# A change to a kernel

A Trainium2 kernel in raw Bass. Each change is traced through the code before it is run; then its result is given, and at the end why.

## The inputs

From the reference program:

~~~python
D_MODEL = 1024
BATCH = 1
SEQ = 256
DEPTH = 2
HEAD_DIM = 64
MOBA_HEADS = 8
MOBA_BLOCK = 256
MOBA_TOPK = 3
MOBA_Q_CHUNK = 32
SSM_D_INNER = D_MODEL
SSM_HEADDIM = 64
SSM_HEADS = SSM_D_INNER // SSM_HEADDIM
SSM_GROUPS = 4
SSM_STATE = 128
SSM_CONV = 4
SSM_CHUNK = 128
DT_MIN = 0.001
DT_MAX = 0.1
A_INIT_MAX = 16.0
DIL_HEADS = D_MODEL // HEAD_DIM
DIL_BRANCHES = ((128, 1), (512, 4), (2048, 16))
DIL_BLOCK = 128
REL_BUCKETS = 32
REL_MAX_DIST = 2048
REL_HEADS = max(MOBA_HEADS, DIL_HEADS)
FFN_DENSE = 2816
N_EXPERTS = 8
MOE_TOPK = 2
FFN_EXPERT = 3584
DEEPNORM_ALPHA = (2.0 * DEPTH) ** 0.25
DEEPNORM_BETA = (8.0 * DEPTH) ** -0.25
LN_EPS = 1e-5
RMS_EPS = 1e-5
N_EVEN = (DEPTH + 1) // 2
N_ODD = DEPTH // 2
MOBA_W = MOBA_HEADS * HEAD_DIM
SSM_BC = SSM_GROUPS * SSM_STATE
SSM_XBC = SSM_D_INNER + 2 * SSM_BC
EVEN_SPLITS = (MOBA_W, 2 * MOBA_W, 3 * MOBA_W, 3 * MOBA_W + SSM_D_INNER, 3 * MOBA_W + SSM_D_INNER + SSM_XBC)
EVEN_MIX = MOBA_W + SSM_D_INNER
~~~

The reference program's inputs, by name, type and shape:

~~~text
x: float32 [1, 256, 1024]
rel_bias: float32 [32, 16]
ln_mix_g: float32 [2, 1024]
ln_mix_b: float32 [2, 1024]
ln_ffn_g: float32 [2, 1024]
ln_ffn_b: float32 [2, 1024]
even_w_in: float32 [1, 1024, 4624]
even_conv_w: float32 [1, 4, 2048]
even_conv_b: float32 [1, 2048]
even_dt_bias: float32 [1, 16]
even_A_log: float32 [1, 16]
even_D: float32 [1, 16]
even_norm_g: float32 [1, 1024]
even_w_out: float32 [1, 1536, 1024]
ffn_w_in: float32 [1, 1024, 5632]
ffn_w_down: float32 [1, 2816, 1024]
odd_w_qkv: float32 [1, 1024, 3072]
odd_w_out: float32 [1, 1024, 1024]
moe_router: float32 [1, 1024, 8]
moe_w_in: float32 [1, 8, 1024, 7168]
moe_w_down: float32 [1, 8, 3584, 1024]
~~~

## The kernel

This version passes the check below. Parts that the changes do not touch are left out, as marked.

~~~python
import math
from contextlib import ExitStack, contextmanager
import numpy as np
import concourse.bass as bass
from concourse import mybir
F32 = mybir.dt.float32
F32R = mybir.dt.float32r
BF16 = mybir.dt.bfloat16
ALU = mybir.AluOpType
ACT = mybir.ActivationFunctionType
AX_X = mybir.AxisListType.X
P = 128
SEQ = 256
D = 1024
TT = SEQ // P
KC = D // P
HD = 64
EH = 8
OH = 16
SH = 16
SG = 4
CONV = 4
XBC_T = 16
FFN = 2816
NE = 8
FE = 3584
BUCKETS = 32
ALPHA = (2.0 * 2) ** 0.25
EPS = 1e-5
QSCALE = HD ** -0.5
MASKED = -1.0e30
RAW = 6
CUT = 3
UNIT = 2048
FFN_STEPS = FFN // 256
FE_STEPS = FE // 512
ROUNDS = SEQ // P
C_ID, C_UP, C_ONE, C_SU, C_JROW, C_REV, C_IDX, C_IDX8 = 0, 128, 256, 384, 512, 640, 768, 776
C_W = 784
# ... lines 40 to 62 left out
class Tally:
    def __init__(self, n=0):
        self.n = n
        self.loops = []
    def at(self, back=0):
        v = self.n - back
        for i, k in self.loops:
            v = i * k + v
        return v
    def up(self, k=1):
        self.n += k
        return self.at()
    def started(self, back=0):
        return bool(self.loops) or self.n - back > 0
@contextmanager
def rounds(eng, count, steps):
    first = {t: t.n for t in steps}
    with eng.Fori(0, count) as i:
        for t, k in steps.items():
            t.loops.append((i, k))
        yield i
    for t, k in steps.items():
        assert t.n - first[t] == k, (t.n - first[t], k)
        t.n = first[t] + k * count
        t.loops.pop()
def trunk(nc, x, rel_bias, ln_mix_g, ln_mix_b, ln_ffn_g, ln_ffn_b, even_w_in, even_conv_w,
# ... lines 89 to 91 left out
    with ExitStack() as ctx:
        def sb(name, shape, dt=F32):
            return ctx.enter_context(nc.sbuf_tensor(name, shape, dt))
        def sem(name):
            return ctx.enter_context(nc.semaphore(name))
# ... lines 97 to 104 left out
        con = sb("con", [P, C_W])
        zt = sb("zt", [P, 512], BF16)
        arena = sb("arena", [P, 17200])
        rel33 = sb("rel33", [BUCKETS + 1, OH])
# ... lines 109 to 123 left out
        l1 = sb("l1", [P, 8, TT])
        rot = sb("rot", [P, NE, 4])
        rtm = sb("rtm", [P, NE, 4])
        cj = sb("cj", [P, 1])
        def area(at, n, **kw):
            return arena[:, at:at + n]
        ident = con[:, C_ID:C_ID + P]
        upper = con[:, C_UP:C_UP + P]
# ... lines 132 to 136 left out
        PADW = SEQ + CONV - 1
# ... lines 138 to 175 left out
        ps = ctx.enter_context(nc.psum_tensor("ps", [P, 8, 512], F32))
        table = nc.dram_tensor("bias_by_distance", [2, OH, 512], F32, kind="Internal").ap()
# ... lines 178 to 220 left out
        ln_sd = sem("ln_sd")
        x_new = sem("x_new")
        dve_seq = sem("dve_seq")
        h_ps = sem("h_ps")
# ... lines 225 to 229 left out
        rt_ps = sem("rt_ps")
        rt_dve = sem("rt_dve")
        rt_act = sem("rt_act")
        pm_sb = sem("pm_sb")
# ... lines 234 to 237 left out
        pmT_sb = sem("pmT_sb")
        down_ps = sem("down_ps")
        yh = sem("yh")
        yl = sem("yl")
        sc_ps = sem("sc_ps")
        sc_add = sem("sc_add")
        zeroed = sem("zeroed")
        done = sem("done")
        EVEN = [("v", 1024), ("z", 1536), ("z", 2048), ("k", 512), ("q", 0),
                ("x", 2560), ("x", 3072), ("x", 3584), ("x", 4096)]
        ODD = [("k", 1024), ("k", 1536), ("q", 0), ("q", 512), ("v", 2048), ("v", 2560)]
        PIECES = {"v": 2, "z": 2, "k": 2, "q": 4, "x": 2}
        pieces = [PIECES[k] for k, _ in EVEN + ODD]
        pieces_by = [sum(pieces[:n + 1]) for n in range(len(pieces))]
        TRANSPOSED = "kqx"
        def groups(heads):
            return ([(0, list(range(h, h + 4))) for h in range(0, heads, 4)]
                    + [(1, list(range(h, h + 2))) for h in range(0, heads, 2)])
        TR_BANKS = [[4, 5, 6, 7], [4, 5, 6, 7, 4, 5], [4, 5, 6, 7], [4, 5, 6, 7], [0, 1, 2, 3], [0, 1, 2, 3]]
        TR_BEFORE = [sum(len(b) for b in TR_BANKS[:n]) for n in range(7)]
        OUT_BANKS = [0, 0, 4]
        block = ctx.enter_context(nc.Block())
        @block.sync
        def _(sp):
            unit = Tally()
            def load(src, chunks):
                slot = unit.n % RAW
                if unit.started(RAW - 1) and (unit.loops or unit.n >= RAW):
                    sp.wait_ge(lo_done, unit.at(RAW - 1))
                dst = raw[:, slot, :].rearrange("p (k n) -> p k n", k=chunks)
                sp.dma_start(dst, src).then_inc(raw_in[slot], 16)
                unit.up()
# ... lines 270 to 278 left out
            def ffn_in(c):
                load(f_in[:, :, bass.ds(c, 256)], KC)
                load(f_in[:, :, bass.ds(c + FFN, 256)], KC)
# ... lines 282 to 296 left out
            def up_block(e, c):
                for half in range(2):
                    load(e_in[:, bass.ds(e, 1), 4 * half:4 * half + 4, bass.ds(c, 512)]
                         .rearrange("p e k n -> p (e k) n"), 4)
            def down_block(e, k):
                for half in range(2):
                    load(e_dn[:, bass.ds(e, 1), bass.ds(k + 2 * half, 2), :]
                         .rearrange("p e k n -> p (e k) n"), 2)
            with rounds(sp, ROUNDS, {unit: 42 * NE}):
                with rounds(sp, NE, {unit: 42}) as e:
# ... lines 307 to 312 left out
                    down_block(e, 4 * (FE_STEPS - 1))
            sp.wait_ge(x_new, 4 * TT)
            sp.dma_start(out[0].rearrange("(t p) c -> p t c", p=P), xn[:, :, :]).then_inc(done, 16)
            sp.wait_ge(done, 16)
        @block.gpsimd
        def _(pool):
            def everywhere(src, n):
                return bass.AP(src.tensor, src.offset, [[0, P], [1, n]])
# ... lines 321 to 332 left out
            pool.memset(xp, 0.0).then_inc(set_up, 1)
            pool.memset(zt[:, :], 0.0).then_inc(set_up, 1)
            pool.wait_ge(tab_sb, 2)
            pool.dma_start(table.rearrange("l h s -> h l s"), tbs).then_inc(tab_out, 16)
# ... lines 337 to 347 left out
            for n, (g, b) in enumerate(((ln_ffn_g[0], ln_ffn_b[0]), (ln_mix_g[1], ln_mix_b[1]), (ln_ffn_g[1], ln_ffn_b[1]))):
                pool.wait_ge(x_new, TT * (n + 1))
                pool.dma_start(gb[:, 0, :], everywhere(g, D)).then_inc(par_in, 16)
                pool.dma_start(gb[:, 1, :], everywhere(b, D)).then_inc(par_in, 16)
        @block.scalar
        def _(act):
            unit = Tally()
            def hi():
                n = unit.n
                turn = 16 * (n // RAW + 1)
                for i, k in unit.loops:
                    turn = i * (16 * k // RAW) + turn
                act.wait_ge(raw_in[n % RAW], turn)
                if unit.loops or n >= CUT:
                    act.wait_ge(w_used, unit.at(CUT - 1))
                act.activation(w_hi[:, n % CUT, :], raw[:, n % RAW, :], ACT.Copy).then_inc(hi_done, 1)
                unit.up()
            def transposed_hi(n):
                dst = mT_hi if len(TR_BANKS[n]) == 6 else xT_hi
                for j, b in enumerate(TR_BANKS[n]):
                    act.wait_ge(tr_ps, TR_BEFORE[n] + j + 1)
                    act.activation(dst[:, 2 * j:2 * j + 2, :].rearrange("p c s -> p (c s)"), ps[:, b, :], ACT.Copy).then_inc(tr_hi, 1)
            def project_evac(n):
# ... lines 371 to 373 left out
                for b in range(2):
# ... lines 375 to 377 left out
                    elif kind == "v":
                        at = c0 - (1024 if even else 2048)
                        act.activation((v_e if even else v_o)[:, b, at:at + 512], src, ACT.Copy).then_inc(proj_sb, 1)
                    elif kind == "k":
                        at = (c0 - (512 if even else 1024)) // P + 2 * b
                        act.activation((kT_e if even else kT_o)[:, at:at + 2, :], src.rearrange("p (c s) -> p c s", c=2), ACT.Copy).then_inc(proj_sb, 1)
                    elif kind == "x":
                        at = (c0 - 2560) // P + 2 * b
                        act.activation(xp[:, at:at + 2, CONV - 1:], src.rearrange("p (c s) -> p c s", c=2), ACT.Copy).then_inc(proj_sb, 1)
                    else:
                        if b == 0:
# ... lines 389 to 394 left out
            def silu_conv(j):
                act.wait_ge(conv_raw, j + 1)
                act.activation(cv[:, 4 * j:4 * j + 4, :], cv[:, 4 * j:4 * j + 4, :], ACT.Silu).then_inc(conv_act, 1)
            p_count = Tally()
            def attention(heads, work, first):
                p = work[:, 0:1024].rearrange("p (b s) -> p b s", b=2)
                for g, (t, hs) in enumerate(groups(heads)):
                    act.wait_ge(neg_max, first + g + 1)
                    if g >= 2:
                        act.wait_ge(pT_ps, first + g - 1)
                    w = 512 // len(hs)
                    for m, h in enumerate(hs):
                        act.activation(p[:, g % 2, m * w:(m + 1) * w], ps[:, g % 2, m * w:(m + 1) * w], ACT.Exp,
                                       bias=rneg[:, g % 2, m:m + 1], scale=QSCALE,
                                       accum_out=rsum[:, t, h:h + 1]).then_inc(p_sb, 1)
            def norm_root(n):
                act.wait_ge(ln_var, n + 1)
                act.activation(rstd[:, :, 1], rstd[:, :, 0], ACT.Sqrt).then_inc(ln_sd, 1)
            transposed_hi(0)
            for n, (kind, _) in enumerate(EVEN):
                hi()
                hi()
                if n >= 1:
                    if n == 6:
                        act.wait_ge(set_up, 4)
                    project_evac(n - 1)
                if n >= 8:
                    silu_conv(n - 8)
            project_evac(len(EVEN) - 1)
            for j in range(1, 4):
                silu_conv(j)
            act.wait_ge(dt_dve, 1)
            act.activation(dts[:, 2, :], dts[:, 1, :], ACT.Exp).then_inc(dt_act, 1)
            act.activation(hpar[:, 1, :], hpar[:, 1, :], ACT.Exp).then_inc(dt_act, 1)
            act.wait_ge(dt_dve, 2)
            act.activation(dts[:, 4, :], dts[:, 3, :], ACT.Ln).then_inc(dt_act, 1)
            attention(EH, work_e, 0)
            for _ in range(CUT):
                hi()
            for b in range(4):
                act.wait_ge(xs_ps, b + 1)
                act.activation(xs[:, b // 2, 512 * (b % 2):512 * (b % 2) + 512], ps[:, b, :], ACT.Copy).then_inc(xs_sb, 1)
            for h in range(SH):
                act.wait_ge(seg_sb, 2 * h + 2)
                if h >= 2:
                    act.wait_ge(y_ps, h - 1)
                act.activation(decay[:, h % 2, :], tmpd[:, h % 2, :], ACT.Exp).then_inc(dec_sb, 1)
            act.wait_ge(dt_dve, 5)
            act.activation(gss[:, 1, :], gss[:, 0, :], ACT.Sqrt).then_inc(dt_act, 1)
            transposed_hi(1)
            for _ in range(3):
                hi()
            norm_root(0)
            hi()
            transposed_hi(2)
            h_c, a_c, t_c = Tally(), Tally(), Tally()
            def ffn_silu():
                act.wait_ge(h_ps, h_c.up())
                if a_c.started():
                    act.wait_ge(a_dve, a_c.at())
                a_c.up()
                act.activation(s_sb, ps[:, 4, :], ACT.Silu).then_inc(s_act, 1)
            def ffn_hi(first=False):
                act.wait_ge(a_dve, a_c.at())
                if not first:
                    act.wait_ge(w_used, unit.at(1))
                act.activation(aT_hi[:, :], a_sb, ACT.Copy).then_inc(aT_h, 1)
            def turned():
                act.wait_ge(aT_ps, t_c.up())
                act.activation(aT_hi[:, :], ps[:, 2, :], ACT.Copy).then_inc(aT_h, 1)
            hi()
            ffn_silu()
            hi()
            ffn_hi(first=True)
            with rounds(act, (FFN_STEPS - 1) // 2, {unit: 6, h_c: 2, a_c: 2}):
                for _ in range(2):
                    hi()
                    hi()
                    ffn_silu()
                    hi()
                    ffn_hi()
            norm_root(1)
            hi()
            hi()
            transposed_hi(3)
            for n in range(len(ODD)):
                if n:
                    hi()
                    hi()
                    project_evac(len(EVEN) + n - 1)
            project_evac(len(EVEN) + len(ODD) - 1)
            attention(OH, work_o, len(groups(EH)))
            for _ in range(2):
                hi()
            transposed_hi(4)
            hi()
            hi()
            norm_root(2)
            transposed_hi(5)
            act.wait_ge(rt_dve, 1)
            act.activation(l1[:, 5, :], l1[:, 4, :], ACT.Exp).then_inc(rt_act, 1)
            ga_c, yd_c = Tally(), Tally()
            def gathered():
                for b in range(2):
                    act.wait_ge(ga_ps, ga_c.up())
                    act.activation(xg_hi[:, 4 * b:4 * b + 4, :].rearrange("p c j -> p (c j)"), ps[:, 6 + b, :], ACT.Copy).then_inc(xg_h, 1)
            def out_parts():
                act.wait_ge(down_ps, yd_c.at())
                yd_c.up()
                for b in range(2):
                    act.activation(y_hi[:, 512 * b:512 * b + 512], ps[:, 4 + b, :], ACT.Copy, scale=cj[:, 0:1]).then_inc(yh, 1)
            def silu():
                act.wait_ge(h_ps, h_c.up())
                act.wait_ge(a_dve, a_c.at())
                a_c.up()
                h_c.up()
                act.activation(s_sb, ps[:, 0, :], ACT.Silu).then_inc(s_act, 1)
            act.wait_ge(zeroed, 3)
            gathered()
            with rounds(act, NE * ROUNDS, {unit: 42, h_c: 2 * FE_STEPS, a_c: FE_STEPS, t_c: FE_STEPS, ga_c: 2, yd_c: 1}):
                hi()
                hi()
                out_parts()
                hi()
                hi()
                silu()
                hi()
                hi()
                turned()
                with rounds(act, FE_STEPS - 1, {unit: 6, h_c: 2, a_c: 1, t_c: 1}):
                    hi()
                    hi()
                    silu()
                    for _ in range(4):
                        hi()
                    turned()
                gathered()
            out_parts()
            norm_root(3)
        @block.vector
        def _(dve):
            unit = Tally()
            own = Tally()
            def mine(ins):
                ins.then_inc(dve_seq, 1)
                own.up()
            def settle():
                dve.wait_ge(dve_seq, own.at())
            def lo():
                n = unit.n
                unit.up()
                dve.wait_ge(hi_done, unit.at())
                dve.tensor_tensor(w_lo[:, n % CUT, :], raw[:, n % RAW, :], w_hi[:, n % CUT, :].bitcast(F32), ALU.subtract).then_inc(lo_done, 1)
            def transposed_lo(n):
                hi_t, lo_t = (mT_hi, mT_lo) if len(TR_BANKS[n]) == 6 else (xT_hi, xT_lo)
                for j, b in enumerate(TR_BANKS[n]):
                    dve.wait_ge(tr_hi, TR_BEFORE[n] + j + 1)
                    dve.tensor_tensor(lo_t[:, 2 * j:2 * j + 2, :].rearrange("p c s -> p (c s)"), ps[:, b, :],
                                      hi_t[:, 2 * j:2 * j + 2, :].rearrange("p c s -> p (c s)").bitcast(F32),
                                      ALU.subtract).then_inc(tr_lo, 1)
            def conv(j):
                dve.wait_ge(proj_sb, pieces_by[5 + j])
                for c in range(4 * j, 4 * j + 4):
                    mine(dve.tensor_scalar(cv[:, c, :], xp[:, c, 0:SEQ], pcol[:, c:c + 1], pcol[:, 64 + c:65 + c], ALU.mult, ALU.add))
                for k in range(1, CONV):
                    settle()
                    for c in range(4 * j, 4 * j + 4):
                        ins = dve.scalar_tensor_tensor(out=cv[:, c, :], in0=xp[:, c, k:k + SEQ], scalar=pcol[:, 16 * k + c:16 * k + c + 1],
                                                       in1=cv[:, c, :], op0=ALU.mult, op1=ALU.add)
                        if k == CONV - 1 and c == 4 * j + 3:
                            ins.then_inc(conv_raw, 1)
                        else:
                            mine(ins)
            def attention(heads, work, first, banks):
                pT = work[:, 1024:2048].rearrange("p (b s) -> p b s", b=2)
                gs = groups(heads)
                def maxima(g):
                    t, hs = gs[g]
                    dve.wait_ge(s_ps, first + g + 1)
                    if g >= 2:
                        dve.wait_ge(p_sb, exps[g - 2])
                    mine(dve.tensor_reduce(rmx[:, g % 2, 0:len(hs)], ps[:, g % 2, :].rearrange("p (h s) -> p h s", h=len(hs)), AX_X, ALU.max))
                    settle()
                    dve.tensor_scalar(rneg[:, g % 2, 0:len(hs)], rmx[:, g % 2, 0:len(hs)], -QSCALE, None, ALU.mult).then_inc(neg_max, 1)
                def turned(g):
                    dve.wait_ge(pT_ps, first + g + 1)
                    if g >= 2:
                        dve.wait_ge(pv_ps, first + g - 1)
                    dve.tensor_copy(pT[:, g % 2, :], ps[:, 2 + g % 2, :]).then_inc(pT_sb, 1)
                base = 0 if heads == EH else EXPS_EVEN
                exps, n = [], base
                for t, hs in gs:
                    n += len(hs)
                    exps.append(n)
                maxima(0)
                for g in range(len(gs)):
                    if g + 1 < len(gs):
                        maxima(g + 1)
                    turned(g)
                dve.wait_ge(p_sb, exps[-1])
                mine(dve.reciprocal(rinv[:, :, 0:heads], rsum[:, :, 0:heads]))
                settle()
                dve.wait_ge(pv_ps, first + len(gs))
                mix = mix_e if heads == EH else mix_o
                for t in range(TT):
                    for half in range(heads // 8):
                        dve.tensor_tensor(mix[:, t, 512 * half:512 * half + 512].rearrange("p (h c) -> p h c", h=8),
                                          ps[:, banks + t * (heads // 8) + half, :].rearrange("p (h c) -> p h c", h=8),
                                          rinv[:, t, 8 * half:8 * half + 8].rearrange("p (h o) -> p h o", o=1).to_broadcast([P, 8, HD]),
                                          ALU.mult).then_inc(att_sb, 1)
            def layer_norm(n, parts):
                for t in range(TT):
                    for half in range(2):
# ... lines 608 to 629 left out
                for t in range(TT):
                    dve.tensor_tensor(xn[:, t, :], xn[:, t, :], gb[:, 1, :], ALU.add).then_inc(x_new, 1)
            EXPS_EVEN = sum(len(hs) for _, hs in groups(EH))
            dve.wait_ge(tab_ps, 1)
# ... lines 634 to 685 left out
            def per_head(a):
                return a.rearrange("p (h o) -> p h o", o=1).to_broadcast([P, SH, HD])
# ... lines 688 to 695 left out
            def differences(h):
                dve.wait_ge(seg_ps, h + 1)
                if h >= 2:
                    dve.wait_ge(dec_sb, h - 1)
                b = 4 + h % 2
                dve.tensor_scalar(tmpd[:, h % 2, 0:256], ps[:, b, 0:256], acs[:, 0, h:h + 1], 0.0, ALU.subtract, ALU.min).then_inc(seg_sb, 1)
                dve.tensor_scalar(tmpd[:, h % 2, 256:384], ps[:, b, 128:256], acs[:, 1, h:h + 1], 0.0, ALU.subtract, ALU.min).then_inc(seg_sb, 1)
            def masked_cb(g):
                dve.wait_ge(cb_ps, g + 1)
                if g >= 2:
                    dve.wait_ge(m_sb, 4 * g - 4)
                b = 6 + g % 2
                dve.tensor_tensor(cbm[:, g % 2, 0:128], ps[:, b, 0:128], upper, ALU.mult).then_inc(cb_sb, 1)
                dve.tensor_copy(cbm[:, g % 2, 128:256], ps[:, b, 128:256]).then_inc(cb_sb, 1)
                dve.tensor_tensor(cbm[:, g % 2, 256:384], ps[:, b, 256:384], upper, ALU.mult).then_inc(cb_sb, 1)
# ... lines 711 to 739 left out
            for t in range(TT):
                y = mix_e[:, t, 512:1536].rearrange("p (g c) -> p g c", g=SG)
                mine(dve.tensor_tensor(y, y, gss[:, 2, SG * t:SG * t + SG].rearrange("p (g o) -> p g o", o=1).to_broadcast([P, SG, gw]), ALU.mult))
            settle()
            dve.wait_ge(par_in, 16)
            mine(dve.tensor_tensor(mix_e[:, 0, 512:1536], mix_e[:, 0, 512:1536], normg, ALU.mult))
            mine(dve.tensor_tensor(mix_e[:, 1, 512:1536], mix_e[:, 1, 512:1536], normg, ALU.mult))
            settle()
            dve.tensor_copy(rtm[:, 0, :], rneg[:, 0, :]).then_inc(mix_sb, 1)
            transposed_lo(1)
            for _ in range(3):
                lo()
            dve.wait_ge(wout_ps, 1)
            layer_norm(0, lambda t, half: ps[:, OUT_BANKS[0] + 2 * t + half, :])
            lo()
            transposed_lo(2)
            h_c, s_c, t_c = Tally(), Tally(), Tally()
            def ffn_gate():
                dve.wait_ge(s_act, s_c.up())
                dve.wait_ge(h_ps, h_c.up())
                dve.tensor_tensor(a_sb, s_sb, ps[:, 5, :], ALU.mult).then_inc(a_dve, 1)
            def act_lo(src):
                dve.wait_ge(aT_h, t_c.up())
                dve.tensor_tensor(aT_lo[:, :], src, aT_hi[:, :].bitcast(F32), ALU.subtract).then_inc(aT_l, 1)
            lo()
            ffn_gate()
            lo()
            act_lo(a_sb)
            with rounds(dve, (FFN_STEPS - 1) // 2, {unit: 6, s_c: 2, h_c: 2, t_c: 2}):
                for _ in range(2):
                    lo()
                    lo()
                    ffn_gate()
                    lo()
                    act_lo(a_sb)
            dve.wait_ge(wout_ps, 2)
            layer_norm(1, lambda t, half: ps[:, OUT_BANKS[1] + 2 * t + half, :])
            lo()
            lo()
            transposed_lo(3)
            for n in range(1, len(ODD)):
                lo()
                lo()
            attention(OH, work_o, len(groups(EH)), 4)
            for _ in range(2):
                lo()
            transposed_lo(4)
            lo()
            lo()
            dve.wait_ge(wout_ps, 3)
            layer_norm(2, lambda t, half: ps[:, OUT_BANKS[2] + 2 * t + half, :])
            transposed_lo(5)
            idx = con[:, C_IDX:C_IDX + NE].rearrange("p (o e) -> p o e", o=1).to_broadcast([P, TT, NE])
            idx8 = con[:, C_IDX8:C_IDX8 + NE].rearrange("p (o e) -> p o e", o=1).to_broadcast([P, TT, NE])
            def L(n):
                return lg[:, n, :].rearrange("p (t e) -> p t e", t=TT)
            def wide(n):
                return l1[:, n, :].rearrange("p (t o) -> p t o", o=1).to_broadcast([P, TT, NE])
            dve.wait_ge(rt_ps, 1)
            mine(dve.tensor_copy(lg[:, 0, :], ps[:, 4, 0:TT * NE]))
            settle()
            for k in range(2):
                mine(dve.tensor_reduce(l1[:, k, :], L(k), AX_X, ALU.max))
                settle()
                mine(dve.tensor_tensor(L(4), L(k), wide(k), ALU.is_equal))
                settle()
                mine(dve.scalar_tensor_tensor(out=L(5), in0=L(4), scalar=-float(NE), in1=idx8, op0=ALU.mult, op1=ALU.add))
                settle()
                mine(dve.tensor_reduce(l1[:, 2 + k, :], L(5), AX_X, ALU.min))
                settle()
                mine(dve.tensor_tensor(L(2 + k), idx, wide(2 + k), ALU.is_equal))
                settle()
                if k == 0:
                    mine(dve.scalar_tensor_tensor(out=L(1), in0=L(2), scalar=-3.0e38, in1=L(0), op0=ALU.mult, op1=ALU.add))
                    settle()
            dve.tensor_tensor(l1[:, 4, :], l1[:, 1, :], l1[:, 0, :], ALU.subtract).then_inc(rt_dve, 1)
            mine(dve.tensor_tensor(L(6), L(2), L(3), ALU.add))
            settle()
            dve.tensor_copy(L(7), L(6)).then_inc(rt_dve, 1)
            dve.wait_ge(rt_act, 1)
            mine(dve.tensor_scalar(l1[:, 6, :], l1[:, 5, :], 1.0, None, ALU.add))
            settle()
            mine(dve.reciprocal(l1[:, 7, :], l1[:, 6, :]))
            settle()
            mine(dve.tensor_tensor(l1[:, 6, :], l1[:, 7, :], l1[:, 5, :], ALU.mult))
            settle()
            mine(dve.tensor_tensor(L(8), L(2), wide(7), ALU.mult))
            mine(dve.tensor_tensor(L(9), L(3), wide(6), ALU.mult))
            settle()
            mine(dve.tensor_tensor(rot[:, :, 2:4].rearrange("p e t -> p t e"), L(8), L(9), ALU.add))
            dve.wait_ge(rt_ps, 2)
            mine(dve.scalar_tensor_tensor(out=lg[:, 1, :], in0=ps[:, 5, 0:TT * NE], scalar=1000.0, in1=lg[:, 7, :], op0=ALU.add, op1=ALU.mult))
            settle()
            mine(dve.tensor_scalar(rot[:, :, 0:2].rearrange("p e t -> p t e"), L(1), 1000.0, None, ALU.subtract))
            settle()
            def select():
                for t in range(TT):
                    dve.tensor_scalar(Pm[:, t, :], jrow, rot[:, 0, t:t + 1], None, ALU.is_equal).then_inc(pm_sb, 1)
            def turn_round():
                mine(dve.tensor_copy(rtm[:, 0:NE - 1, :], rot[:, 1:NE, :]))
                mine(dve.tensor_scalar(rtm[:, NE - 1, 0:2], rot[:, 0, 0:2], float(P), None, ALU.subtract))
                mine(dve.tensor_copy(rtm[:, NE - 1, 2:4], rot[:, 0, 2:4]))
                settle()
                mine(dve.tensor_copy(rot[:, :, :], rtm[:, :, :]))
                settle()
            ga_c, y_c, sc_c, mt_c, sa_c = Tally(), Tally(), Tally(), Tally(), Tally()
            def gathered():
                for b in range(2):
                    dve.wait_ge(xg_h, ga_c.up())
                    dve.tensor_tensor(xg_lo[:, 4 * b:4 * b + 4, :].rearrange("p c j -> p (c j)"), ps[:, 6 + b, :],
                                      xg_hi[:, 4 * b:4 * b + 4, :].rearrange("p c j -> p (c j)").bitcast(F32), ALU.subtract).then_inc(xg_l, 1)
            def out_parts():
                dve.wait_ge(yh, y_c.up(2))
                for b in range(2):
                    dve.scalar_tensor_tensor(out=y_lo[:, 512 * b:512 * b + 512], in0=ps[:, 4 + b, :], scalar=cj[:, 0:1],
                                             in1=y_hi[:, 512 * b:512 * b + 512].bitcast(F32), op0=ALU.mult, op1=ALU.subtract).then_inc(yl, 1)
            def add_back():
                for t in range(TT):
                    for half in range(2):
                        dve.wait_ge(sc_ps, sc_c.up())
                        a = acc[:, t, 512 * half:512 * half + 512]
                        dve.tensor_tensor(a, a, ps[:, SC_BANKS[2 * t + half], :], ALU.add).then_inc(sc_add, 1)
            def gate():
                dve.wait_ge(s_act, s_c.up())
                dve.wait_ge(h_ps, h_c.up(2))
                dve.tensor_tensor(a_sb, s_sb, ps[:, 1, :], ALU.mult).then_inc(a_dve, 1)
            dve.memset(ps[:, 4:6, :], 0.0).then_inc(zeroed, 1)
            dve.memset(cj[:, :], 0.0).then_inc(zeroed, 1)
            dve.memset(PmT.bitcast(F32), 0.0).then_inc(zeroed, 1)
            mine(dve.memset(acc, 0.0))
            settle()
            select()
            gathered()
            with rounds(dve, NE * ROUNDS, {unit: 42, s_c: FE_STEPS, h_c: 2 * FE_STEPS, t_c: FE_STEPS, ga_c: 2, y_c: 2, sc_c: 4, mt_c: 1, own: 5 - 1 + 0}):
                lo()
                lo()
                out_parts()
                lo()
                lo()
                lo()
                gate()
                lo()
                add_back()
                act_lo(ps[:, 2, :])
                dve.wait_ge(pmT_ps, mt_c.up())
                dve.tensor_copy(PmT, ps[:, 3, 0:SEQ]).then_inc(pmT_sb, 1)
                dve.tensor_copy(cj[:, :], ps[:, 3, SEQ:SEQ + 1]).then_inc(pmT_sb, 1)
                turn_round()
                select()
                with rounds(dve, FE_STEPS - 1, {unit: 6, s_c: 1, h_c: 2, t_c: 1}):
                    lo()
                    lo()
                    lo()
                    gate()
                    lo()
                    lo()
                    lo()
                    act_lo(ps[:, 2, :])
                gathered()
            dve.wait_ge(pmT_sb, 2 * NE * ROUNDS)
            out_parts()
            add_back()
            dve.wait_ge(sc_add, 4 * (NE * ROUNDS + 1))
            layer_norm(3, lambda t, half: acc[:, t, 512 * half:512 * half + 512])
        @block.tensor
        def _(pe):
            unit = Tally()
            def arrive():
                slot = unit.n % CUT
                unit.up()
                pe.wait_ge(lo_done, unit.at())
                return slot
            def mm(o, a, b, start=False):
                return pe.matmul(o, a, b, start=start, stop=True, skip_group_check=True)
            def mm3(o, a_hi, a_lo, b_hi, b_lo, start=False):
                mm(o, a_hi, b_hi, start)
                mm(o, a_hi, b_lo)
                return mm(o, a_lo, b_hi)
            def turn_parts(n, src):
                for j, b in enumerate(TR_BANKS[n]):
                    if j >= 4:
                        pe.wait_ge(tr_lo, TR_BEFORE[n] + j - 3)
                    for c in range(2):
                        for t in range(TT):
                            col = (2 * j + c) * P
                            ins = pe.transpose(ps[:, b, c * SEQ + t * P:c * SEQ + t * P + P], src[:, t, col:col + P], ident)
                    ins.then_inc(tr_ps, 1)
            def project(n):
                kind = (EVEN + ODD)[n][0]
                if n >= 2:
                    pe.wait_ge(proj_sb, pieces_by[n - 2])
                b0 = 2 * (n % 2)
                for half in range(2):
                    slot = arrive()
                    w = [a[:, slot, :].rearrange("p (k n) -> p k n", k=4) for a in (w_hi, w_lo)]
                    for j in range(4 if kind in TRANSPOSED else 2):
                        for k in range(4):
                            kc = 4 * half + k
                            if kind in TRANSPOSED:
                                o = ps[:, b0 + j // 2, (j % 2) * SEQ:(j % 2) * SEQ + SEQ]
                                cols = slice(j * P, j * P + P)
                                ins = mm3(o, w[0][:, k, cols], w[1][:, k, cols], xT_hi[:, kc, :], xT_lo[:, kc, :],
                                          start=(kc == 0 and j % 2 == 0))
                            else:
                                toks = slice(j * P, j * P + P)
                                ins = mm3(ps[:, b0 + j, :], xT_hi[:, kc, toks], xT_lo[:, kc, toks], w[0][:, k, :], w[1][:, k, :], start=(kc == 0))
                    ins.then_inc(w_used, 1)
                mm(ps[:, b0, 0:2], zt[:, 0:P], zt[:, 0:2]).then_inc(proj_ps, 1)
            def attention(heads, first, work, banks):
                F = F_e if heads == EH else F_o
                q = qz_e if heads == EH else qz_o
                k = kT_e if heads == EH else kT_o
                v = v_e if heads == EH else v_o
                p = work[:, 0:1024].rearrange("p (b s) -> p b s", b=2)
                pT = work[:, 1024:2048].rearrange("p (b s) -> p b s", b=2)
                gs = groups(heads)
                exps, n = [], 0 if heads == EH else sum(len(hs) for _, hs in groups(EH))
                for t, hs in gs:
                    n += len(hs)
                    exps.append(n)
                def logits(g):
                    t, hs = gs[g]
                    if g >= 2:
                        pe.wait_ge(p_sb, exps[g - 2])
                    w = 512 // len(hs)
                    o = ps[:, g % 2, :]
                    mm(o.rearrange("p (h s) -> p h s", h=len(hs)), rev, F[:, hs[0]:hs[0] + len(hs), SEQ - w:SEQ], start=True)
                    for m, h in enumerate(hs):
                        ins = mm(o[:, m * w:(m + 1) * w], q[:, h, t * P:t * P + P], k[:, h // 2, 0:w])
                    ins.then_inc(s_ps, 1)
                def turn(g):
                    pe.wait_ge(p_sb, exps[g])
                    if g >= 2:
                        pe.wait_ge(pT_sb, first + g - 1)
                    for j in range(4):
                        ins = pe.transpose(ps[:, 2 + g % 2, j * P:j * P + P], p[:, g % 2, j * P:j * P + P], ident)
                    ins.then_inc(pT_ps, 1)
                def values(g):
                    t, hs = gs[g]
                    pe.wait_ge(pT_sb, first + g + 1)
                    for m, h in enumerate(hs):
                        b = banks + t * (heads // 8) + h // 8
                        for kc in range(t + 1):
                            j = m * (t + 1) + kc
                            ins = mm(ps[:, b, (h % 8) * HD:(h % 8) * HD + HD], pT[:, g % 2, j * P:j * P + P],
                                     v[:, kc, h * HD:h * HD + HD], start=(h % 8 == 0 and kc == 0))
                    ins.then_inc(pv_ps, 1)
# ... lines 987 to 994 left out
            def project_out(n, chunks, banks):
                for _ in range(chunks // 2):
# ... lines 997 to 1007 left out
                    ins.then_inc(w_used, 1)
                mm(ps[:, banks, 0:2], zt[:, 0:P], zt[:, 0:2]).then_inc(wout_ps, 1)
            pe.wait_ge(con_in, 160)
            for l in range(2):
                mm(ps[0:OH, l, :], rel33[:, :], hot[:, l, :], start=True)
            pe.transpose(ps[:, 2, 0:80], crow, ident[0:80, 0:80]).then_inc(tab_ps, 1)
            turn_parts(0, xn)
# ... lines 1015 to 1025 left out
            pe.wait_ge(dt_dve, 3)
            mm(ps[:, 5, 0:SH], upper, dts[:, 1, 0:SH], start=True)
            mm(ps[:, 5, SH:2 * SH], ones, dts[:, 1, 0:SH])
            mm(ps[:, 5, SH:2 * SH], upper, dts[:, 1, SH:2 * SH]).then_inc(acs_ps, 1)
# ... lines 1030 to 1040 left out
            def sums(h):
                if h >= 2:
                    pe.wait_ge(seg_sb, 2 * h - 2)
                b = 4 + h % 2
                mm(ps[:, b, 0:256], dts[:, 1, h:h + 1].to_broadcast([P, P]), upper_ones, start=True)
                mm(ps[:, b, 128:256], dts[:, 1, SH + h:SH + h + 1].to_broadcast([P, P]), upper).then_inc(seg_ps, 1)
            def group_cb(g):
                if g >= 2:
                    pe.wait_ge(cb_sb, 3 * (g - 1))
                B, C = cv[:, 8 + g, :], cv[:, 12 + g, :]
                mm(ps[:, 6 + g % 2, 0:256], B[:, 0:P], C, start=True)
                mm(ps[:, 6 + g % 2, 256:384], B[:, P:SEQ], C[:, P:SEQ]).then_inc(cb_ps, 1)
            group_cb(0)
            sums(0)
            sums(1)
            for h in range(SH):
# ... lines 1057 to 1063 left out
                M = decay[:, h % 2, :]
# ... lines 1065 to 1074 left out
            project_out(0, 12, 0)
            pe.wait_ge(x_new, TT)
            turn_parts(2, xn)
            s_c, t_c, a_c = Tally(), Tally(), Tally()
            for b in range(4):
                mm(ps[:, b, :], zt[:, 0:P], zt[:, :], start=True)
            pe.wait_ge(tr_lo, TR_BEFORE[3])
            def ffn_up():
                if a_c.started():
                    pe.wait_ge(a_dve, a_c.at())
                a_c.up()
                for bank in (4, 5):
# ... lines 1087 to 1093 left out
                    ins.then_inc(w_used, 1)
                mm(ps[:, 4, 0:2], zt[:, 0:P], zt[:, 0:2]).then_inc(h_ps, 1)
            def ffn_down():
                pe.wait_ge(aT_l, t_c.up())
                slot = arrive()
                w = [a[:, slot, :].rearrange("p (k n) -> p k n", k=2) for a in (w_hi, w_lo)]
                for k in range(2):
                    for t in range(TT):
                        toks = slice(k * SEQ + t * P, k * SEQ + t * P + P)
                        for half in range(2):
                            cols = slice(512 * half, 512 * half + 512)
                            ins = mm3(ps[:, 2 * t + half, :], aT_hi[:, toks], aT_lo[:, toks], w[0][:, k, cols], w[1][:, k, cols])
                ins.then_inc(w_used, 1)
            ffn_up()
            with rounds(pe, (FFN_STEPS - 1) // 2, {unit: 6, t_c: 2, a_c: 2}):
                for _ in range(2):
                    ffn_up()
                    ffn_down()
            ffn_down()
            mm(ps[:, 0, 0:2], zt[:, 0:P], zt[:, 0:2]).then_inc(wout_ps, 1)
            pe.wait_ge(x_new, 2 * TT)
            turn_parts(3, xn)
            pe.wait_ge(tr_lo, TR_BEFORE[4])
            for n in range(len(EVEN), len(EVEN) + len(ODD)):
                project(n)
            pe.wait_ge(proj_sb, pieces_by[-1])
            pe.wait_ge(F_in, 32)
            attention(OH, len(groups(EH)), work_o, 4)
            pe.wait_ge(att_sb, 2 + 4)
            turn_parts(4, mix_o)
            pe.wait_ge(tr_lo, TR_BEFORE[5])
            project_out.kc = 0
            project_out(2, 8, 4)
            pe.wait_ge(x_new, 3 * TT)
            turn_parts(5, xn)
            pe.wait_ge(tr_lo, TR_BEFORE[6])
            pe.wait_ge(con_in, 176)
            for t in range(TT):
                for kc in range(KC):
                    for part in (xT_hi, xT_lo):
                        ins = mm(ps[:, 4, t * NE:t * NE + NE], part[:, kc, t * P:t * P + P].bitcast(F32), rout[:, kc, :],
                                 start=(t == 0 and kc == 0 and part is xT_hi))
            ins.then_inc(rt_ps, 1)
            pe.wait_ge(rt_dve, 2)
            mm(ps[:, 5, 0:NE], strict, lg[:, 7, 0:NE], start=True)
            mm(ps[:, 5, NE:2 * NE], ones, lg[:, 7, 0:NE])
            mm(ps[:, 5, NE:2 * NE], strict, lg[:, 7, NE:2 * NE]).then_inc(rt_ps, 1)
            pm_c, xg_c, y_c, pt_c, sa_c, se_c = Tally(), Tally(), Tally(), Tally(), Tally(), Tally()
            def gather():
                pe.wait_ge(pm_sb, pm_c.up(2))
                for b in range(2):
                    for c in range(4):
                        kc = 4 * b + c
                        for t in range(TT):
                            ins = mm(ps[:, 6 + b, c * P:c * P + P], xn[:, t, kc * P:kc * P + P], Pm[:, t, :], start=(t == 0))
                    ins.then_inc(ga_ps, 1)
            def up(bank):
                for half in range(2):
                    slot = arrive()
                    w = [a[:, slot, :].rearrange("p (k n) -> p k n", k=4) for a in (w_hi, w_lo)]
                    for k in range(4):
                        kc = 4 * half + k
                        ins = mm3(ps[:, bank, :], xg_hi[:, kc, :], xg_lo[:, kc, :], w[0][:, k, :], w[1][:, k, :], start=(kc == 0))
                    ins.then_inc(w_used, 1)
                mm(ps[:, bank, 0:2], zt[:, 0:P], zt[:, 0:2]).then_inc(h_ps, 1)
            def turn():
                pe.wait_ge(a_dve, a_c.at())
                for c in range(4):
                    ins = pe.transpose(ps[:, 2, c * P:c * P + P], a_sb[:, c * P:c * P + P], ident)
                ins.then_inc(aT_ps, 1)
            def down():
                pe.wait_ge(aT_l, t_c.up())
                for u in range(2):
                    slot = arrive()
                    w = [a[:, slot, :].rearrange("p (k n) -> p k n", k=2) for a in (w_hi, w_lo)]
                    for k in range(2):
                        rows = slice((2 * u + k) * P, (2 * u + k) * P + P)
                        for half in range(2):
                            cols = slice(512 * half, 512 * half + 512)
                            ins = mm3(ps[:, 4 + half, :], aT_hi[:, rows], aT_lo[:, rows], w[0][:, k, cols], w[1][:, k, cols])
                    ins.then_inc(w_used, 1)
            def scatter():
                pe.wait_ge(yl, y_c.up(2))
                for t in range(TT):
                    for half in range(2):
                        n = 2 * t + half
                        if n == 3:
                            pe.wait_ge(sc_add, sa_c.at() + 1)
                        cols = slice(512 * half, 512 * half + 512)
                        mm(ps[:, SC_BANKS[n], :], PmT[:, t * P:t * P + P], y_hi[:, cols], start=True)
                        mm(ps[:, SC_BANKS[n], :], PmT[:, t * P:t * P + P], y_lo[:, cols]).then_inc(sc_ps, 1)
                sa_c.up(4)
            def gate_up():
                pe.wait_ge(a_dve, a_c.at())
                a_c.up()
                up(0)
                up(1)
            gather()
            with rounds(pe, NE * ROUNDS, {unit: 42, pm_c: 2, xg_c: 2, y_c: 2, sa_c: 4, t_c: FE_STEPS, a_c: FE_STEPS, pt_c: 2}):
                pe.wait_ge(xg_l, xg_c.up(2))
                gate_up()
                scatter()
                for b in range(2):
                    mm(ps[:, 4 + b, :], zt[:, 0:P], zt[:, :], start=True)
                turn()
                pe.wait_ge(sc_add, sa_c.at())
                for t in range(TT):
                    pe.transpose(ps[:, 3, t * P:t * P + P], Pm[:, t, :], ident)
                for t in range(TT):
                    ins = mm(ps[:, 3, SEQ:SEQ + 1], Pm[:, t, :], rot[:, 0, 2 + t:3 + t], start=(t == 0))
                ins.then_inc(pmT_ps, 1)
                with rounds(pe, FE_STEPS - 1, {unit: 6, t_c: 1, a_c: 1}):
                    gate_up()
                    down()
                    turn()
                pe.wait_ge(pmT_sb, pt_c.up(2))
                gather()
                down()
                mm(ps[:, 4, 0:2], zt[:, 0:P], zt[:, 0:2]).then_inc(down_ps, 1)
            scatter()
SC_BANKS = [6, 7, 3, 6]
_INS = ["x", "rel_bias", "ln_mix_g", "ln_mix_b", "ln_ffn_g", "ln_ffn_b", "even_w_in", "even_conv_w",
        "even_conv_b", "even_dt_bias", "even_A_log", "even_D", "even_norm_g", "even_w_out",
        "ffn_w_in", "ffn_w_down", "odd_w_qkv", "odd_w_out", "moe_router", "moe_w_in", "moe_w_down"]
_OUTS = [((1, SEQ, D), "float32")]
def kernel(**inputs):
    import numpy as _np
    import concourse.bacc as _bacc
    from concourse import mybir as _mybir
    from concourse.bass_utils import run_bass_kernel_spmd as _run
    nc = _bacc.Bacc("TRN2", target_bir_lowering=False, num_devices=1)
    arrays, args = {}, []
    named = [(n, _np.ascontiguousarray(inputs[n])) for n in _INS]
    named += list(zip(("const", "hot"), shape_constants()))
    for name, a in named:
        arrays[f"in_{name}_dram"] = a
        args.append(nc.dram_tensor(f"in_{name}_dram", a.shape, _mybir.dt.from_np(a.dtype), kind="ExternalInput").ap())
    for i, (shape, dtype) in enumerate(_OUTS):
        args.append(nc.dram_tensor(f"out_{i}_dram", shape, _mybir.dt.from_np(_np.dtype(dtype)), kind="ExternalOutput").ap())
    trunk(nc, *args)
    r = _run(nc, [arrays], core_ids=[0])
    return r.results[0]["out_0_dram"]
~~~

## The check

Each version is built for the chip and then run in the instruction-level simulator with its race detector on. The run must end, and the outputs must be finite and agree with the reference within bounds. A version can fail by a data race, a semaphore race, a deadlock, NaN or inf, wrong values, a read of memory that it has not written, or a refusal by the build. The simulator fills memory that was never written with NaN and refuses most reads of bytes that still belong to an earlier tile.

## Change 1, to the kernel above

~~~diff
--- before.py
+++ after.py
@@ -499,8 +499,7 @@
                     act.wait_ge(ga_ps, ga_c.up())
                     act.activation(xg_hi[:, 4 * b:4 * b + 4, :].rearrange("p c j -> p (c j)"), ps[:, 6 + b, :], ACT.Copy).then_inc(xg_h, 1)
             def out_parts():
-                act.wait_ge(down_ps, yd_c.at())
-                yd_c.up()
+                act.wait_ge(down_ps, yd_c.up())
                 for b in range(2):
                     act.activation(y_hi[:, 512 * b:512 * b + 512], ps[:, 4 + b, :], ACT.Copy, scale=cj[:, 0:1]).then_inc(yh, 1)
             def silu():
@@ -509,7 +508,7 @@
                 a_c.up()
                 h_c.up()
                 act.activation(s_sb, ps[:, 0, :], ACT.Silu).then_inc(s_act, 1)
-            act.wait_ge(zeroed, 3)
+            act.wait_ge(zeroed, 2)
             gathered()
             with rounds(act, NE * ROUNDS, {unit: 42, h_c: 2 * FE_STEPS, a_c: FE_STEPS, t_c: FE_STEPS, ga_c: 2, yd_c: 1}):
                 hi()
@@ -832,6 +831,8 @@
             settle()
             mine(dve.tensor_scalar(rot[:, :, 0:2].rearrange("p e t -> p t e"), L(1), 1000.0, None, ALU.subtract))
             settle()
+            dve.tensor_copy(rtm[:, 0, 0:2], rot[:, 0, 0:2]).then_inc(rt_dve, 1)
+            dve.wait_ge(rt_dve, 3)
             def select():
                 for t in range(TT):
                     dve.tensor_scalar(Pm[:, t, :], jrow, rot[:, 0, t:t + 1], None, ALU.is_equal).then_inc(pm_sb, 1)
@@ -863,7 +864,6 @@
                 dve.wait_ge(s_act, s_c.up())
                 dve.wait_ge(h_ps, h_c.up(2))
                 dve.tensor_tensor(a_sb, s_sb, ps[:, 1, :], ALU.mult).then_inc(a_dve, 1)
-            dve.memset(ps[:, 4:6, :], 0.0).then_inc(zeroed, 1)
             dve.memset(cj[:, :], 0.0).then_inc(zeroed, 1)
             dve.memset(PmT.bitcast(F32), 0.0).then_inc(zeroed, 1)
             mine(dve.memset(acc, 0.0))
@@ -1188,6 +1188,9 @@
                 a_c.up()
                 up(0)
                 up(1)
+            pe.wait_ge(rt_dve, 3)
+            mm(ps[:, 4, :], zt[:, 0:P], zt[:, :], start=True)
+            mm(ps[:, 5, :], zt[:, 0:P], zt[:, :], start=True).then_inc(down_ps, 1)
             gather()
             with rounds(pe, NE * ROUNDS, {unit: 42, pm_c: 2, xg_c: 2, y_c: 2, sa_c: 4, t_c: FE_STEPS, a_c: FE_STEPS, pt_c: 2}):
                 pe.wait_ge(xg_l, xg_c.up(2))
~~~

### Trace

1. The hunks, in order.
 - ACT `out_parts`: the wait on `down_ps` moves from `yd_c.at()` to `yd_c.up()`, one higher.
 - ACT: the wait on `zeroed` drops from 3 to 2.
 - DVE: a new copy `rot[:, 0, 0:2]` to `rtm[:, 0, 0:2]` increments `rt_dve`, then `dve.wait_ge(rt_dve, 3)`.
 - DVE: the memset of `ps[:, 4:6, :]` is removed, with its `zeroed` increment.
 - PE: a wait on `rt_dve` 3, then zero matmuls into banks 4 and 5; the second increments `down_ps`.

2. Count of `down_ps`. The preamble gives 1, and each of NE * ROUNDS = 16 trips ends in one `down_ps` increment, 17 in all. On ACT, `up()` in trip i returns i*1 + 1: 1 at i=0, 9 at i=8, 16 at i=15. `rounds` requires a step of 1 for `yd_c`, and one `up()` per trip gives it. After the loop n is 16, so the final `out_parts` waits for 17, the last increment. Trip 1 waits for 2, the end of PE trip 0, which is the event the old value 1 named. The counts agree.

3. Can the wait for 1 be met by a later increment, or block forever? PE's trip 0 runs `scatter`, which waits `yl` 2; DVE's `out_parts` gives it after `yh` 2, which ACT gives after its `down_ps` wait. Hence increment 2 cannot precede the first wait's passing. The preamble needs only `rt_dve` 3, before the loop, so no cycle arises through it.

4. Count of `rt_dve`. Printed increments are `l1[:, 4, :]` (1), `L(7)` (2) and the new copy (3). PE's earlier wait for 2 precedes the matmuls that give `rt_ps` 2. DVE waits `rt_ps` 2 before reaching increment 3, so that wait cannot be met by the new one. ACT waits for 1 and then gives `rt_act`, for which DVE waits before increment 3. DVE's own wait for 3 follows its own increment, so it ends when the copy completes.

5. Does the new copy read or overwrite live bytes? `rot[:, :, 0:2]` is written by a `mine(...)` subtract followed by `settle()`, so the read follows completion. `rtm[:, 0, :]` was last written by the copy giving `mix_sb`, whose use is as a token far earlier. The next writer, `turn_round`, comes after the wait for 3. Source and destination are fp32 SBUF `[P, 2]`, legal on DVE.

6. Do the new matmuls collide with DVE on banks 4 and 5? DVE reads bank 4 in `mine(dve.tensor_copy(lg[:, 0, :], ps[:, 4, ...]))` and settles; it reads bank 5 in the `scalar_tensor_tensor` to `lg[:, 1, :]` and settles. Both finish before the copy that gives `rt_dve` 3. The Trainium skill calls for guarding PSUM by bank, and this chain does so. `layer_norm(2)` on banks 4 to 7 comes earlier still, before `x_new` 3 * TT. ACT between these points reads banks 6 and 7 only in `gathered()`.

7. Are the zeros right? `zt` is `[P, 512]` BF16, set to 0.0 by GpSimd; `zt[:, 0:P]` by `zt[:, :]` yields 128 by 512 fp32, one full bank per matmul. `start=True` overwrites every element, stale router logits included. The increment sits on the second matmul; the skill states matmuls complete in program order, so bank 4 is also done.

8. The readers. ACT waits `down_ps` 1 before reading banks 4 and 5; DVE reads them after `yh` 2, which follows both ACT reads. Later PE zeroing in trip 0 comes after `yl` 2. The removed memset took no wait with it.

9. `zeroed` now comes from `cj` and `PmT`, total 2. Is `cj` ready for ACT's `scale=cj[:, 0:1]`? The wait for 2 needs both increments. DVE's own `cj` read comes after `yh`, hence after that wait, and PE's `PmT` read comes after `yl`. No printed third user waits for 3.

10. `gather()` follows the new matmuls on PE and waits `pm_sb` 2; `select()` on DVE waits for nothing from PE there. First-trip output is 0 * 0 in `y_hi` and `y_lo`, so `scatter` adds 0 to `acc`, which was set to zero and settled.

11. Weighing: no fault is found. The riskiest access is PE's write of bank 5 after DVE's router read, closed by `pe.wait_ge(rt_dve, 3)` behind the settled reads. The omitted lines do not appear to bear on these buffers. The forecast is a pass.

Verdict before the run: it passes the check (chance of passing: 93 in 100).

### Result

The version passed the check.

## Why change 1 passed

A near version failed with a data race:

~~~text
PsumBankConflict: PSUM bank conflict (core 0): DVE READ(ps) and the earlier PE WRITE(ps) both use PSUM bank 5, partitions 0-31, and nothing orders them: the earlier instruction is PE instruction #3286 and engine DVE is only synchronized with PE instructions through #3284.
Prior Instruction I-4537 :  PE Matmult wait:S[x_new]>=6 out=[dt.float32@ps_set+2560:[[4096, 128], [1, 512]]] in=[dt.bfloat16@zt_set:[[512, 128], [1, 512]], dt.bfloat16@zt_set:[[512, 128], [1, 128]]] start_tensor_calc=True stop_tensor_calc=True tile_size=(128, 128) tile_position=(0, 0)  update:S[down_ps]++1
[cut]
~~~

From that version to this one:

~~~diff
--- before.py
+++ after.py
@@ -1189,8 +1189,7 @@
                 up(0)
                 up(1)
+            pe.wait_ge(rt_dve, 3)
             mm(ps[:, 4, :], zt[:, 0:P], zt[:, :], start=True)
-            pe.wait_ge(x_new, 3 * TT)
             mm(ps[:, 5, :], zt[:, 0:P], zt[:, :], start=True).then_inc(down_ps, 1)
-            pe.wait_ge(rt_dve, 3)
             gather()
             with rounds(pe, NE * ROUNDS, {unit: 42, pm_c: 2, xg_c: 2, y_c: 2, sa_c: 4, t_c: FE_STEPS, a_c: FE_STEPS, pt_c: 2}):
~~~

The rule comes from the Trainium skill's PSUM page: two engines must not touch one bank and quadrant at once, so accesses need ordering by bank. The message enforces the same rule.

The fragile place is PE's zeroing of bank 5. DVE still reads router results there in the `scalar_tensor_tensor` with `in0=ps[:, 5, 0:TT * NE]`, which comes after `rt_ps` 2. The earlier `pe.wait_ge(rt_dve, 2)` is no cover, since `L(7)` gives that increment before this read. It does cover bank 4, whose read was settled before `L(7)`.

Here the added copy gives `rt_dve` 3 only after the bank 5 read and its dependent subtract are settled, and `pe.wait_ge(rt_dve, 3)` stands before both zero matmuls.

In the near version that wait followed the matmuls. The bank 5 matmul carried only `x_new` 6, which `layer_norm(2)` meets before the router matmuls. The message shows `wait:S[x_new]>=6`, `out` in bank 5 and `update:S[down_ps]++1`, with DVE synchronized through PE #3284 against #3286. That DVE read is likely the router read; the message does not name its instruction.

The output side holds because `down_ps` counts 1 plus 16 trips, and the last `out_parts` waits for 17.

The trace in hindsight. The forecast was right. Step 6 decided it: both router reads settle before the copy that gives `rt_dve` 3, and PE waits for 3 before zeroing. Recounted against the code: `down_ps` waits of 1, 9, 16 and finally 17; `rt_dve` 1, 2, 3; `zeroed` 2; `pm_sb` 2. No step that bears on the verdict is found false; the last sentence of step 6 is inexact, since between `layer_norm(2)` and `rt_dve` 3 ACT reads banks 0 to 3 in `transposed_hi(5)`, and its `gathered()` waits for `ga_ps`, which PE gives only after the zero matmuls, but neither touches banks 4 and 5. Step 6's remark on `layer_norm(2)` and banks 4 to 7 rests partly on left-out lines, though `OUT_BANKS[2]` is 4; step 11's "do not appear to bear" covers the other omitted lines without evidence. The simulator's pass settles in the simulator the doubts on count, deadlock and race. No run on a chip is shown.

To carry over. When zeroing of a PSUM bank moves from one engine to another, find the last read of each bank separately and check that the new writer's wait follows it: here `rt_dve` 2 covered bank 4 but only `rt_dve` 3 covered bank 5.
